# A change to a kernel

A Trainium2 kernel in raw Bass. Each change is traced through the code before it is run; then its result is given, and at the end why.

## The inputs

From the reference program:

~~~python
D_MODEL = 1024
BATCH = 1
SEQ = 512
DEPTH = 2
DN_HEADS = 8
DN_HEAD_DIM = 128
DN_WIDTH = DN_HEADS * DN_HEAD_DIM
DN_CONV = 5
DN_CHUNK = 64
SW_HEADS = 16
SW_KV_HEADS = 4
SW_HEAD_DIM = 64
SW_WINDOW = 128
SW_BLOCK = 128
ROPE_THETA = 10000.0
FFN_HIDDEN = ((8 * D_MODEL // 3 + 255) // 256) * 256
DN_ALPHA = (2.0 * DEPTH) ** 0.25
DN_BETA = (8.0 * DEPTH) ** -0.25
LN_EPS = 1e-5
RMS_EPS = 1e-6
COL_SIZES = (
    3 * DN_WIDTH,
    DN_WIDTH,
    2 * DN_HEADS,
    2 * DN_HEADS,
    SW_HEADS * SW_HEAD_DIM,
    SW_KV_HEADS * SW_HEAD_DIM,
    SW_KV_HEADS * SW_HEAD_DIM,
    2 * D_MODEL,
)
IN_COLS = sum(COL_SIZES)
kernel_name = "hybrid_deltanet_swa_deepnorm_encoder"
_drawn_inputs = setup_inputs
def setup_inputs(seed: int = 0) -> dict:
    key = jax.random.key(seed)
    ks = jax.random.split(key, 20)
    f32 = jnp.float32
    nrm = lambda k, shape, scale: jax.random.normal(k, shape, f32) * scale
    x = jax.random.normal(ks[0], (BATCH, SEQ, D_MODEL), f32)
    w_in = nrm(ks[1], (DEPTH, D_MODEL, IN_COLS), D_MODEL ** -0.5)
    conv_w = nrm(ks[2], (DEPTH, DN_CONV, 3 * DN_WIDTH), DN_CONV ** -0.5)
    a_log = jnp.log(jax.random.uniform(ks[3], (DEPTH, 2, DN_HEADS), f32, 1.0, 16.0))
    dt = jnp.exp(jax.random.uniform(ks[4], (DEPTH, 2, DN_HEADS), f32,
                                    math.log(1e-3), math.log(1e-1)))
    dt_bias = dt + jnp.log(-jnp.expm1(-dt))
    dn_norm_w = 1.0 + nrm(ks[5], (DEPTH, DN_HEAD_DIM), 0.02)
    sinks = nrm(ks[6], (DEPTH, SW_HEADS), 0.5)
    w_branch_a = nrm(ks[7], (DEPTH, DN_WIDTH, D_MODEL), DN_WIDTH ** -0.5)
    w_branch_b = nrm(ks[8], (DEPTH, SW_HEADS * SW_HEAD_DIM, D_MODEL),
                     (SW_HEADS * SW_HEAD_DIM) ** -0.5)
    w_out = nrm(ks[9], (DEPTH, D_MODEL, D_MODEL), D_MODEL ** -0.5 * DN_BETA)
    ln1_g = 1.0 + nrm(ks[10], (DEPTH, D_MODEL), 0.02)
    ln1_b = nrm(ks[11], (DEPTH, D_MODEL), 0.02)
    w_gate_up = nrm(ks[12], (DEPTH, D_MODEL, 2 * FFN_HIDDEN), D_MODEL ** -0.5)
    w_down = nrm(ks[13], (DEPTH, FFN_HIDDEN, D_MODEL), FFN_HIDDEN ** -0.5 * DN_BETA)
    ln2_g = 1.0 + nrm(ks[14], (DEPTH, D_MODEL), 0.02)
    ln2_b = nrm(ks[15], (DEPTH, D_MODEL), 0.02)
    return {"x": x, "w_in": w_in, "conv_w": conv_w, "a_log": a_log,
            "dt_bias": dt_bias, "dn_norm_w": dn_norm_w, "sinks": sinks,
            "w_branch_a": w_branch_a, "w_branch_b": w_branch_b, "w_out": w_out,
            "ln1_g": ln1_g, "ln1_b": ln1_b, "w_gate_up": w_gate_up,
            "w_down": w_down, "ln2_g": ln2_g, "ln2_b": ln2_b}
def setup_inputs(seed=0):
    import zlib
    import numpy as np
    out = dict(_drawn_inputs(seed))
    spreads = {}
    factors = {'dn_norm_w': 8.0, 'sinks': 8.0}
    for name, (base, spread) in spreads.items():
        noise = np.random.default_rng([zlib.crc32(name.encode()), seed]).standard_normal(out[name].shape)
        drawn = base * np.exp(spread * noise) if base else spread * noise
        out[name] = jnp.asarray(drawn.astype(out[name].dtype))
    for name, factor in factors.items():
        out[name] = (out[name] * factor).astype(out[name].dtype)
    return out
~~~

## The kernel

This version passes the check below. Parts that the changes do not touch are left out, as marked.

~~~python
from contextlib import ExitStack
import numpy as np
import concourse.bass as bass
from concourse import mybir
F32 = mybir.dt.float32
F32R = mybir.dt.float32r
BF16 = mybir.dt.bfloat16
F16 = mybir.dt.float16
I32 = mybir.dt.int32
ALU = mybir.AluOpType
ACT = mybir.ActivationFunctionType
AX_X = mybir.AxisListType.X
P = 128
SEQ = 512
D = 1024
DEPTH = 2
CHUNKS = SEQ // P
KT = D // P
# ... lines 19 to 21 left out
GROUPS = 4
HD = 64
GQ = 4
# ... lines 25 to 27 left out
ALPHA = (2.0 * DEPTH) ** 0.25
LN_EPS = 1e-5
RMS_EPS = 1e-6
ATT_SCALE = HD ** -0.5
NEG_BIG = 1.0e30
E_SCALE = 1024.0
# ... lines 34 to 52 left out
C_TRIF = P
C_TRIB = 2 * P
C_ALL = 3 * P
SIDE = [("k", 0), ("k", 1)] + [("q", n) for n in range(KT)] + [("v", 0), ("v", 1)]
ROPED = 2 + KT
FILL = []
# ... lines 59 to 69 stand in the diff
SHARE = dict(zip(SPOTS, (2, 1, 2, 1, 2, 1, 1, 2, 2, 2, 1, 1, 3, 1, 1, 3)))
SHARE_LAST = dict(zip(SPOTS, (2, 2, 2, 2, 2, 2, 2, 2, 3, 2, 2, 2, 3, 0, 0, 0)))
def share(h, spot):
    return (SHARE_LAST if h == HEADS - 1 else SHARE)[spot]
ISSUED = {}
_n = sum(AHEAD)
# ... lines 76 to 79 left out
T_G, T_NEG_CUM, T_EG, T_NEG_EG, T_BETA, T_NEG_BETA = range(6)
SMALL = 8
def trunk(nc, x_in, stream, w_ba, conv_w, a_log, dt_bias, dn_norm, sinks, ln_rows, ln_cols, consts, masks, trig_in, out):
    with ExitStack() as ctx:
        base = [nc.sbuf_base + (-nc.sbuf_base) % 64]
        def place(name, shape, dt, at=None):
            size = int(np.prod(shape[1:])) * (2 if dt in (BF16, F16) else 4)
            if at is None:
                at = base[0]
                base[0] += size + (-size) % 32
            return nc.alloc_sbuf_tensor_at(name, shape, dt, offset=at)
        def sem(name):
            return ctx.enter_context(nc.semaphore(name))
        PS = ctx.enter_context(nc.psum_tensor("PS", [P, 8, 512], F32))
# ... lines 94 to 107 left out
        mx, mn, es, den, rd = (place(f"att_{n}", [P, GQ], F32) for n in range(5))
        id_bf = place("id_bf", [P, P], BF16)
        id_16 = place("id_16", [P, P], F16)
        minus_two = place("minus_two", [P, P], F16)
        neg_bf = [place(f"neg_bf{r}", [P, P], BF16) for r in range(2)]
        cw = place("cw", [P, DEPTH * U_QKV, CONV], F32)
        dn_w = place("dn_w", [P, DEPTH], F32)
        ln_c = place("ln_c", [P, DEPTH * 2, 2, KT], F32)
# ... lines 116 to 121 stand in the diff
        ln_st = place("ln_st", [P, CHUNKS, 12], F32)
        ln_mv = place("ln_mv", [P, CHUNKS, 2], F32)
        ln_rs = place("ln_rs", [P, CHUNKS, 1], F32)
        ln_nm = place("ln_nm", [P, CHUNKS, 1], F32)
        big = base[0]
        KB = 1024
# ... lines 128 to 151 left out
        for r in range(2):
            at = work[0]
            NAl.append(head_buf(f"NAl{r}", blk, F16))
            V.append(head_buf(f"V{r}", blk, F16))
            NAT.append(place(f"NAT{r}", blk, F32, at))
            at = work[0]
            X.append(head_buf(f"X{r}", blk, F16))
            Y.append(head_buf(f"Y{r}", blk, F16))
            TMP.append(place(f"TMP{r}", blk, F32, at))
# ... lines 161 to 174 left out
        kz = place("kz", [P, GROUPS, SEQ], F32, big + 112 * KB)
        pr = place("pr", [P, GQ, 3, P], F32, big + 96 * KB)
        pT = place("pT", [P, 3, 512], F32, big + 102 * KB)
        o_g = place("o_g", [P, CHUNKS, GQ * HD], F32, big + 108 * KB)
# ... lines 179 to 207 left out
        def released(l, p):
            return l * ((len(ORDER) + 1 - p % 2) // 2) + p // 2
# ... lines 210 to 212 left out
        def new_blocks(lev, upper):
            size = 1 << lev
            pairs = [(slice(at, at + size), slice(at + size, at + 2 * size)) for at in range(0, P, 2 * size)]
# ... lines 216 to 223 left out
        ready_bf = sem("ready_bf")
# ... lines 225 to 280 left out
        fill_free = [sem(f"fill_free{p}") for p in range(2)]
# ... lines 282 to 301 left out
        stats_step = sem("stats_step")
        probs = sem("probs")
        den_step = sem("den_step")
        qs_mm = [sem(f"qs_mm{r}") for r in range(2)]
        sink_exp = sem("sink_exp")
        p_turned = sem("p_turned")
# ... lines 308 to 341 left out
        def _(sp):
            for c in range(CHUNKS // 2):
                sp.dma_start(x[:, c, :], x_in[:, c, :]).then_inc(x_loaded[c], 16)
            for l in range(0, DEPTH):
# ... lines 346 to 355 left out
            sp.wait_ge(x_affine, (DEPTH * 2 - 1) * 8 + 2)
            sp.dma_start(out[:, 2, :], x[:, 2, :]).then_inc(stored, 16)
            for half in range(2):
                sp.wait_ge(x_affine, (DEPTH * 2 - 1) * 8 + 5 + half)
# ... lines 360 to 363 left out
        def _(pool):
            for l in range(0, DEPTH):
                def rotate(j):
# ... lines 367 to 374 left out
                    if kind == "q":
                        TT(qx[:, n, :], qx[:, n, :], turned, ALU.add).then_inc(rope_done, 1)
                    else:
                        for half in range(2):
                            part = slice(half * HD, (half + 1) * HD)
                            TT(kz[part, n * 2 + half, :], qx[part, n, :], turned[part], ALU.add).then_inc(rope_done, 1)
                            pool.wait_ge(rope_done, l * (ROPED + 2) + j * 2 + half + 1)
                def split_ba():
# ... lines 383 to 387 left out
                    nc.gpsimd.tensor_tensor(parts[2], parts[0], parts[1].bitcast(F32), ALU.subtract).then_inc(ba_split, 1)
                for u in range(l * UNITS, (l + 1) * UNITS):
# ... lines 390 to 395 left out
                    for n, w in enumerate(parts):
# ... lines 397 to 399 left out
                        nc.gpsimd.tensor_tensor(wl[s][:, w], w_raw[s][:, w], wh[s][:, w].bitcast(F32),
                                                ALU.subtract).then_inc(split_done, 1)
                    f = u % UNITS - U_QKV - SLOTS
                    if 0 <= f < U_FILL and FILL[f][0] in "qk":
                        rotate(SIDE.index(FILL[f]))
                    f = u % UNITS - U_QKV - U_FILL - 2
                    if 0 <= f < KT // 2:
                        for i in (2 * f, 2 * f + 1):
                            pool.wait_ge(oz_hi, l * KT + i + 1)
                            nc.gpsimd.tensor_tensor(ozl[:, i, :], flat(raw[:, i, :, :]), ozh[:, i, :].bitcast(F32),
                                                    ALU.subtract).then_inc(oz_lo, 1)
            pool.wait_ge(ln_loaded, DEPTH * 64)
            for c in (0, 1):
                pool.wait_ge(x_norm, (DEPTH * 2 - 1) * 4 + c + 1)
                nc.gpsimd.tensor_tensor(x[:, c, :], x[:, c, :], ln_g[:], ALU.mult).then_inc(x_affine_pool, 1)
                pool.wait_ge(x_affine_pool, c * 2 + 1)
                nc.gpsimd.tensor_tensor(x[:, c, :], x[:, c, :], ln_b[:], ALU.add).then_inc(x_affine_pool, 1)
        @block.tensor
        def _(pe):
# ... lines 419 to 507 left out
            for l in range(0, DEPTH):
                def qkv_unit(i, s):
                    pe.wait_ge(conv_step, (l * U_QKV + i * 2 + s - 1) * (CONV - 1))
                    feature_unit(unit_ready(l * PAIRS + AT_QKV + i, s), s, xh, xl)
                def qkv_turn(i, s):
                    pe.wait_ge(conv_silu, l * U_QKV + i * 2 + s + 1)
                    for c in range(CHUNKS):
                        ins = nc.tensor.transpose(PS[:, 2 + s, c * P:(c + 1) * P],
                                                  conv_act[s][:, c * P:(c + 1) * P], ident)
                    ins.then_inc(tok_ready, 1)
                feature_pair(l * PAIRS + AT_QKV, l * 16)
                pe.wait_ge(ready_bf, 7)
                pe.wait_ge(ba_split, l * 2 + 2)
                for k in range(KT):
                    ins = product(PS[0:32, 4, :], bah[:, k, :], bal[:, k, :], xh[:, k, :], xl[:, k, :],
                                  k == 0, k == KT - 1)
                ins.then_inc(ba_mm, 1)
                def decay_inputs():
                    pe.wait_ge(baT_ready, l + 1)
                    settle(pe)
                    for c in range(CHUNKS):
                        ins = nc.tensor.transpose(PS[:, 5, c * 32:(c + 1) * 32], baT[:, c * P:(c + 1) * P],
# ... lines 530 to 538 left out
                def fill(count):
                    for p, k in STEPS[filled[0]:filled[0] + count]:
                        kind, n, f = ORDER[p]
                        bank = fill_bank(p)
                        if k == 0:
                            pe.wait_ge(fill_free[p % 2], released(l, p))
# ... lines 545 to 549 left out
                        elif kind == "t":
                            j = SIDE.index(("v", n))
# ... lines 552 to 556 left out
                        else:
                            pair, odd = divmod(AT_FILL * 2 + f, 2)
# ... lines 559 to 613 left out
                def head(h, s, more):
                    n = l * HEADS + h
                    for lev in range(1, 7):
                        for r in range(2):
                            if lev == 1:
                                pe.wait_ge(na_hi, n * 2 + r + 1)
                            pe.wait_ge(y_upd[r], n * 7 + lev)
# ... lines 621 to 624 left out
                        fill(share(h, f"L{lev}"))
                        for r in range(2):
                            if lev == 1 and r == 1:
                                pe.wait_ge(na_lo, n * 2 + 2)
                            pe.wait_ge(v_ready[r], n * 6 + lev)
                            pe.wait_ge(x_upd[r], n * 7 + lev)
# ... lines 631 to 634 left out
                            alone = lev in BLOCK_LEVELS
# ... lines 636 to 729 left out
                def score(n):
                    g, b = divmod(n, CHUNKS)
                    lo, hi = max(b - 1, 0), min(b + 2, CHUNKS)
                    for j in range(hi - lo):
                        masked = lo + j != b
                        for q in range(GQ):
                            ins = mm(PS[:, j, q * P:(q + 1) * P], qx[:, g // 2 * GQ + q, b * P:(b + 1) * P],
                                     kz[:, g, (lo + j) * P:(lo + j + 1) * P], start=q == 0, stop=not masked,
                                     skip_group_check=True)
                        if masked:
                            mask = neg_bf[0 if lo + j < b else 1]
                            ins = mm(PS[:, j, :].rearrange("p (q t) -> p q t", q=GQ), id_bf[:], rows(mask[:]),
                                     start=False, stop=True, skip_group_check=True)
                    ins.then_inc(scores, 1)
                def block_unit(n, first):
                    pair, odd = divmod(AT_ATT * 2 + n, 2)
# ... lines 746 to 761 left out
                for n in range(GROUPS * CHUNKS):
                    g, b = divmod(n, CHUNKS)
                    m = l * GROUPS * CHUNKS + n
                    lo, hi = max(b - 1, 0), min(b + 2, CHUNKS)
                    pe.wait_ge(probs, m * 4 + 4)
                    settle(pe)
                    if b > 0 and n < GROUPS * CHUNKS - 1:
                        score(n + 1)
                    if n == 0:
                        for p in range(2):
                            pe.wait_ge(fill_free[p], released(l + 1, p))
                    for j in range(hi - lo):
                        for q in range(GQ):
                            ins = nc.tensor.transpose(PS[:, 4 + j, q * P:(q + 1) * P], pr[:, q, j, :], ident)
                    ins.then_inc(p_turned, 1)
# ... lines 777 to 786 left out
                    for q in range(GQ):
# ... lines 788 to 816 left out
                if l < DEPTH - 1:
                    turn_normed(l, 1)
        @block.scalar
        def _(act):
            A = nc.scalar.activation
# ... lines 822 to 827 left out
            def store_normed(l, n):
                m = l * 2 + n
                def scaled(k):
# ... lines 831 to 833 left out
                    A(xf[k % 3][:], PS[:, k, :], ACT.Identity, bias=offset, scale=gain).then_inc(xf_act, 1)
# ... lines 835 to 850 left out
            for dst, src in ((cw[:], conv_w), (exp_a[:], a_log.partition_broadcast(P)),
                             (dtb[:], dt_bias.partition_broadcast(P)), (cst[:, P:], consts[:, P:]),
                             (lev_mask[:], masks),
                             (dn_w[:], dn_norm), (snk[:], sinks.partition_broadcast(P))):
# ... lines 855 to 860 left out
            A(exp_a[:], exp_a[:], ACT.Exp).then_inc(ready_bf, 1)
            for l in range(0, DEPTH):
# ... lines 863 to 868 left out
                def fill_out(upto):
                    for p in range(acted[0], upto):
                        kind, n, f = ORDER[p]
                        src = PS[:, fill_bank(p), :]
                        if f is not None:
                            unit_full(l * PAIRS + AT_FILL + f // 2, f % 2)
                        if kind in "zg":
                            nc.scalar.copy(flat(raw[:, n + (HEADS if kind == "g" else 0), :, :]),
                                           src).then_inc(fill_free[p % 2], 1)
                        elif kind == "t":
                            act.wait_ge(v_turned, l * 2 + n + 1)
                            act.wait_ge(rope_done, roped(l, ROPED - 1))
                            act.wait_ge(v_stored, l * 2 + n)
                            nc.scalar.copy(v_tok[:, :, n * P:(n + 1) * P],
                                           src.rearrange("p (c t) -> p c t", c=CHUNKS)).then_inc(v_stored, 1)
                            act.wait_ge(v_stored, l * 2 + n + 1)
                            act.sem_inc(fill_free[p % 2], 1)
                        elif kind in "qkv":
                            j = SIDE.index((kind, n))
                            straight, turned = side_tiles(j)
                            if j >= 2:
                                act.wait_ge(rope_done, roped(l, min(j, ROPED + 1) - 2))
                            elif l > 0:
                                act.wait_ge(x_parked, l * CHUNKS * 16)
                            nc.scalar.copy(straight, src).then_inc(side_raw, 1)
                            act.wait_ge(side_raw, l * len(SIDE) + j + 1)
                            if kind == "v":
                                act.sem_inc(fill_free[p % 2], 1)
                                continue
                            for a in range(4):
                                to, of = (slice(32 * q, 32 * q + 32) for q in (a, a ^ 1))
                                act.dma_start(turned[to], straight[of]).then_inc(side_shift[j % 2], 16)
                    acted[0] = max(acted[0], upto)
                def head_out(i):
# ... lines 903 to 908 stand in the diff
                    act.wait_ge(ba_mm, l * 2 + 1)
                    A(baT[:], PS[0:32, 4, :], ACT.Copy).then_inc(baT_ready, 1)
                def decay_curves():
                    act.wait_ge(gate_dve, l * 19 + 4)
                    A(sm[3][:], sm[2][:], ACT.Exp).then_inc(gate_act, 1)
                def decay_logs():
                    act.wait_ge(gate_dve, l * 19 + 5)
                    A(sm[5][:], sm[4][:], ACT.Ln).then_inc(gate_act, 1)
                    A(sm[9][:], ba[:, :, 0:16], ACT.Sigmoid).then_inc(gate_act, 1)
                def decay_exponents():
                    act.wait_ge(gate_dve, l * 19 + 13)
                    A(tab[:, :, T_EG].rearrange("p h r c -> p h (r c)"),
                      tab[:, :, T_NEG_CUM].rearrange("p h r c -> p h (r c)"), ACT.Exp,
                      scale=-1.0).then_inc(gate_act, 1)
                def key_norms():
                    act.wait_ge(gate_dve, l * 19 + 17)
                    A(rn[:], rn[:], ACT.Sqrt).then_inc(gate_act, 1)
                def conv_centre(i, s):
                    unit_full(l * PAIRS + AT_QKV + i, s)
                    w = cw[:, bass.ds(l * U_QKV + i * 2 + s, 1), MID:MID + 1].rearrange("p a b -> p (a b)")
                    A(conv_acc[s][:], PS[:, s, :], ACT.Copy, scale=w).then_inc(conv_centred, 1)
                def conv_activate(i, s):
                    act.wait_ge(conv_step, (l * U_QKV + i * 2 + s + 1) * (CONV - 1))
                    A(conv_act[s][:], conv_acc[s][:], ACT.Silu).then_inc(conv_silu, 1)
                def keep_tokens(i, s, squares):
                    act.wait_ge(tok_ready, l * U_QKV + i * 2 + s + 1)
                    if squares:
                        act.wait_ge(tok_stored, l * U_QKV + i * 2 + s + 1)
                        for c in range(CHUNKS):
                            A(sq[:, c, :], PS[:, 2 + s, c * P:(c + 1) * P], ACT.Square,
                              accum_out=rn[:, bass.ds(i * 2 + s, 1), c].rearrange("p a -> p a"))
# ... lines 940 to 946 left out
                def front_decays(m, t):
                    for r in range(2):
                        edge = P - 1 if r == 0 else 0
                        act.wait_ge(g_rows, m * 2 + r + 1)
                        A(egl[t][r][:], PS[:, 4 + r, :].rearrange("p (c t) -> p c t", c=CHUNKS)[:, :, edge], ACT.Exp)
                        for c in range(CHUNKS):
                            ins = A(DT[r][:, c, :], PS[:, 4 + r, c * P:(c + 1) * P], ACT.Exp,
                                    bias=ht[t][:, T_NEG_CUM, r, c:c + 1])
# ... lines 955 to 984 left out
                def head(h, s, more):
                    n = l * HEADS + h
                    for lev in range(1, 7):
                        for r in range(2):
                            act.wait_ge(vx_mm[r], n * 6 + lev)
                            if lev in BLOCK_LEVELS:
                                new = PS[:, 3 * r + 2, :].rearrange("p (c t) -> p c t", c=CHUNKS)
                                for a, b in new_blocks(lev, r == 1):
# ... lines 993 to 995 left out
                                copy(X[r][:].rearrange("p c t -> p (c t)"), PS[:, 3 * r + 2, :]).then_inc(x_upd[r], 1)
                        if lev % 2 == 0:
                            fill_out(ISSUED[h, f"L{lev}"])
                        if not more and lev == 1:
                            act.wait_ge(rno_dve, l * 4 + 1)
                            A(rno[:, 0:HEADS - 1, :], rno[:, 0:HEADS - 1, :], ACT.Sqrt).then_inc(rno_act, 1)
# ... lines 1002 to 1007 stand in the diff
                          scale=E_SCALE).then_inc(e_ready[r], 1)
                    if more:
                        front_turned(n + 1, 1 - s)
# ... lines 1011 to 1016 stand in the diff
                            c = chunk[r]
                            act.wait_ge(tr_mm[r], n * 4 + step + 1)
                            if step == 0:
                                act.wait_ge(bdl_done, n * 2 + r + 1)
                            A(VN[r][:], PS[:, r, 2 * P:3 * P], ACT.Copy,
                              scale=ht[s][:, T_BETA, r, c:c + 1]).then_inc(vn_ready[r], 1)
                            if step < CHUNKS - 1:
                                A(VS[r][:], PS[:, r, 2 * P:3 * P], ACT.Copy,
                                  scale=bdl[s][r][:, c:c + 1]).then_inc(vs_ready[r], 1)
                        if step in (1, 2) and not more:
                            fill_out(ISSUED[h, f"S{step - 1}"])
                        if step > 0:
                            for r in range(2):
                                c = chunk[r]
                                act.wait_ge(qs_mm[r], n * 3 + step)
                                A(O1[r][:], PS[:, 2 + r, 0:P], ACT.Copy,
                                  scale=ht[s][:, T_EG, r, c:c + 1]).then_inc(o1_ready[r], 1)
                        if step == 1:
                            if more:
                                front_decays(n + 1, 1 - s)
                            fill_out(ISSUED[h, "S0"])
                            if not more:
                                head_out(6)
                        if step == 2:
                            fill_out(ISSUED[h, "S1"])
                    fill_out(ISSUED[h, "S2"])
                    if more:
                        front_high(n + 1)
                        fill_out(ISSUED[h, "P2"])
                    act.wait_ge(o_sum, (n + 1) * 4)
                    for c in range(CHUNKS):
                        ins = A(raw[:, bass.ds(h + 2 * HEADS, 1), c, :].rearrange("p a t -> p (a t)"),
                                o_dn[:, bass.ds(h, 1), c, :].rearrange("p a t -> p (a t)"), ACT.Square,
                                accum_out=rno[:, bass.ds(h, 1), c].rearrange("p a -> p a"))
                    ins.then_inc(o_ss, 1)
                for i in range(0, HEADS // 2 - 1):
                    head(i * 2, 0, True)
                    head(i * 2 + 1, 1, True)
                head(HEADS - 2, 0, True)
# ... lines 1056 to 1064 stand in the diff
                        act.wait_ge(osw_t, l * KT + g * 2 + t + 1)
                        copy(swh[:, g * 2 + t, :], PS[:, bank, :]).then_inc(osw_hi, 1)
# ... lines 1067 to 1082 stand in the diff
                        unit_full(l * PAIRS + AT_ATT + (n - 1) // 2, (n - 1) % 2)
                        copy(gate_b[:, n - 1, :], PS[:, 3, :]).then_inc(att_free, 1)
                    if n < KT // 2:
                        for i in (2 * n, 2 * n + 1):
                            act.wait_ge(oz_ready, l * KT + i + 1)
                            copy(ozh[:, i, :], flat(raw[:, i, :, :])).then_inc(oz_hi, 1)
                    act.wait_ge(p_turned, m + 1)
                    copy(pT[:, 0, :], PS[:, 4, :]).then_inc(pT_act, 1)
                    if n == KT - 1:
                        for j in range(KT):
                            A(gate_a[:, j, :], gate_a[:, j, :], ACT.Sigmoid).then_inc(gate_sig, 1)
                group_out(GROUPS - 1)
                act.wait_ge(scores, (l + 1) * GROUPS * CHUNKS)
                for c in range(CHUNKS):
                    act.dma_start(x[:, c, :], (x_in if l == 0 else x_park)[:, c, :]).then_inc(x_back, 16)
                for j in range(KT):
                    A(gate_b[:, j, :], gate_b[:, j, :], ACT.Sigmoid).then_inc(gate_sig, 1)
                act.wait_ge(o_scaled, (l + 1) * GROUPS * CHUNKS)
                if l < DEPTH - 1:
                    act.wait_ge(pv_mm, (l + 1) * GROUPS * CHUNKS)
# ... lines 1103 to 1113 left out
                def normed(n):
                    m = l * 2 + n
                    for c in range(CHUNKS):
                        act.wait_ge(ln_var, m * 4 + c + 1)
                        A(ln_rs[:, c, :], ln_rs[:, c, :], ACT.Sqrt).then_inc(ln_sqrt, 1)
                        act.wait_ge(ln_factor, m * 8 + c * 2 + 2)
                        w = slice(0, D if c < CHUNKS - 1 else D // 2)
                        A(x[:, c, w], x[:, c, w], ACT.Identity, bias=ln_nm[:, c, :],
                          scale=ln_rs[:, c, :]).then_inc(x_norm, 1)
                normed(0)
                store_normed(l, 0)
                for i in range(0, FT // 2):
                    for j in range(2):
                        n = (l * 11 + i) * 2 + j
                        unit_full(l * PAIRS + AT_GU + i * 2 + j, 0)
                        A(sg[j][:], PS[:, 2 * j, :], ACT.Silu).then_inc(ff_silu, 1)
                        act.wait_ge(ff_h, n + 3)
                        A(hh[:, bass.ds(i * 2 + j, 1), :].rearrange("p a t -> p (a t)"), hf[j][:],
                          ACT.Copy).then_inc(ff_hi, 1)
                if l == DEPTH - 1:
                    norm_rows(l, 1)
                normed(1)
                if l < DEPTH - 1:
                    store_normed(l, 1)
        @block.vector
        def _(dve):
            TT = nc.vector.tensor_tensor
            TS = nc.vector.tensor_scalar
            STT = nc.vector.scalar_tensor_tensor
            def store_lo(hi_done, base_count, hi, lo, done):
                for k in range(KT):
                    dve.wait_ge(hi_done, base_count + k + 1)
                    TT(lo[:, k, :], PS[:, k, :], hi[:, k, :].bitcast(F32), ALU.subtract).then_inc(done, 1)
            def unit_full(pair, s):
                dve.wait_ge(unit_done, pair * 2 + s + 1)
            store_lo(x_hi, 0, xh, xl, x_lo)
            dve.wait_ge(small_loaded, 16 * SMALL)
            nc.vector.tensor_copy(id_bf[:], ident).then_inc(ready_bf, 1)
            nc.vector.tensor_copy(id_16[:], ident).then_inc(ready_bf, 1)
            TS(minus_two[:], ident, -2.0, None, ALU.mult).then_inc(ready_bf, 1)
# ... lines 1154 to 1162 stand in the diff
                dve.wait_ge(x_t, m * 8 + 16)
                dve.wait_ge(x_norm, m * 4 + 4)
                dve.wait_ge(x_norm_tail, m + 1)
                TT(x[:, c, :], x[:, c, :], ln_g[:], ALU.mult).then_inc(x_affine, 1)
            def output_offset(l, n, c):
                m = l * 2 + n
                dve.wait_ge(x_affine, m * 8 + c + 1)
                TT(x[:, c, :], x[:, c, :], ln_b[:], ALU.add).then_inc(x_affine, 1)
            for l in range(0, DEPTH):
# ... lines 1172 to 1175 left out
                bias = dtb[:, bass.ds(l * 16, 16)].unsqueeze(1).broadcast_to([P, CHUNKS, 16])
                ea = exp_a[:, bass.ds(l * 16, 16)].unsqueeze(1).broadcast_to([P, CHUNKS, 16])
                def decay_inputs():
                    dve.wait_ge(ba_mm, l * 2 + 2)
                    link(nc.vector.tensor_copy(ba[:].rearrange("p c n -> p (c n)"), PS[:, 5, 0:128]), 1)
                    link(TT(sm[0][:], ba[:, :, 16:32], bias, ALU.add), 2)
                    link(TS(sm[1][:], sm[0][:], -1.0, None, ALU.mult), 3)
                    link(TT(sm[2][:], sm[0][:], sm[1][:], ALU.min), 4)
                def decay_rates():
                    dve.wait_ge(gate_act, l * 5 + 1)
                    link(TS(sm[4][:], sm[3][:], 1.0, None, ALU.add), 5)
                    link(STT(sm[6][:], sm[4][:], 1.0, sm[3][:], ALU.subtract, ALU.subtract), 6)
# ... lines 1188 to 1190 left out
                    link(TT(sm[5][:], sm[5][:], sm[7][:], ALU.subtract), 9)
                    nc.vector.scalar_tensor_tensor(sm[1][:], sm[0][:], 0.0, sm[5][:], ALU.max,
                                                   ALU.add).then_inc(gate_pre, 1)
                    dve.wait_ge(gate_pre, l + 1)
                    link(TT(sm[8][:], sm[1][:], ea, ALU.mult), 10)
                def decay_tables():
                    for r in range(2):
                        ins = TS(tab[:, :, T_G, r, :].rearrange("p h c -> p c h"), sm[8][:, :, r * 8:(r + 1) * 8], -1.0,
# ... lines 1199 to 1201 left out
                    for r in range(2):
                        ins = TS(tab[:, :, T_NEG_CUM, r, :].rearrange("p h c -> p c h"),
# ... lines 1204 to 1207 left out
                    for kind, sign in ((T_BETA, 1.0), (T_NEG_BETA, -1.0)):
                        for r in range(2):
                            ins = TS(tab[:, :, kind, r, :].rearrange("p h c -> p c h"), sm[9][:, :, r * 8:(r + 1) * 8],
                                     sign, None, ALU.mult)
                        link(ins, 14 + (kind == T_NEG_BETA))
                def decay_signs():
                    dve.wait_ge(gate_act, l * 5 + 4)
                    link(TS(tab[:, :, T_NEG_EG].rearrange("p h r c -> p h (r c)"),
                            tab[:, :, T_EG].rearrange("p h r c -> p h (r c)"), -1.0, None, ALU.mult), 16)
                def key_norms():
                    dve.wait_ge(tok_stored, l * U_QKV + 2 * HEADS + 1)
                    link(TS(rn[:], rn[:], RMS_EPS, None, ALU.add), 17)
                def key_scales():
                    dve.wait_ge(gate_act, l * 5 + 5)
                    link(nc.vector.reciprocal(rn[:], rn[:]), 18)
                    link(TS(rn[:, 0:HEADS, :], rn[:, 0:HEADS, :], float(P) ** -0.5, None, ALU.mult), 19)
# ... lines 1224 to 1254 left out
                def conv_pair(i):
                    for s in range(2):
                        tile = l * U_QKV + i * 2 + s
                        dve.wait_ge(conv_centred, tile + 1)
                        for step, tap in enumerate((0, 1, 3, 4)):
# ... lines 1260 to 1264 left out
                            STT(conv_acc[s][:, lo:hi], PS[:, s, lo + d:hi + d], w, conv_acc[s][:, lo:hi], ALU.mult,
                                ALU.add).then_inc(conv_step, 1)
                for g in range(GROUPS):
# ... lines 1268 to 1291 left out
                def fill_out(upto):
                    for p in range(timed[0], upto):
                        kind, n, f = ORDER[p]
                        src = PS[:, fill_bank(p), :]
                        if kind in "qk":
                            j = SIDE.index((kind, n))
                            dve.wait_ge(trig_loaded, l * 16 + 16)
                            dve.wait_ge(side_raw, l * len(SIDE) + j + 1)
                            if j >= 2:
                                dve.wait_ge(rope_done, roped(l, j - 2))
                            TT(qx[:, n, :], src, trig[:, 0, :], ALU.mult).then_inc(rope_cos, 1)
                            dve.wait_ge(rope_cos, l * ROPED + j + 1)
                            dve.sem_inc(fill_free[p % 2], 1)
                        elif kind == "o":
                            dve.wait_ge(on_turned, l * HEADS + n + 1)
                            dve.wait_ge(z_silu, l * HEADS + n + 1)
                            z = flat(raw[:, n, :, :])
                            STT(z, src, dn_w[:, l:l + 1], z, ALU.mult, ALU.mult).then_inc(oz_ready, 1)
                            dve.wait_ge(oz_ready, l * HEADS + n + 1)
                            dve.sem_inc(fill_free[p % 2], 1)
                    timed[0] = max(timed[0], upto)
                def head(h, s, more):
# ... lines 1314 to 1316 left out
                    def output(step):
                        for r in range(2):
# ... lines 1319 to 1327 left out
                            TT(o if step < CHUNKS // 2 else OT[r][:], PS[:, 2 + r, P:2 * P], O1[r][:],
                               ALU.add).then_inc(o_out[r], 1)
                        if step >= CHUNKS // 2:
                            for r in range(2):
# ... lines 1332 to 1334 left out
                                TT(o, o, OT[r][:], ALU.add).then_inc(o_sum, 1)
                    for lev in range(1, 7):
                        for r in range(2):
                            dve.wait_ge(v_mm[r], n * 6 + lev)
                            if lev == 1:
                                dve.wait_ge(y_upd[r], n * 7 + 1)
                            TT(V[r][:], bank(3 * r), rows(y_mask[r][lev]), ALU.mult).then_inc(v_ready[r], 1)
                        if lev == 1:
                            for r in range(2):
                                dve.wait_ge(na_hi, n * 2 + r + 1)
                                TT(NAl[r][:], bank(4 + r), NAh[r][:], ALU.subtract).then_inc(na_lo, 1)
                        for r in range(2):
                            dve.wait_ge(xv_mm[r], n * 6 + lev)
                            if lev in BLOCK_LEVELS:
                                for a, b in new_blocks(lev, r == 0):
                                    ins = nc.vector.tensor_copy(Y[r][a, :, b], bank(3 * r + 1)[a, :, b])
                                ins.then_inc(y_upd[r], 1)
                            else:
                                TT(Y[r][:], bank(3 * r + 1), Y[r][:], ALU.add).then_inc(y_upd[r], 1)
                        if lev in (3, 5):
                            fill_out(ISSUED[h, f"L{lev - 1}"])
                        if not more and lev == 1:
                            dve.wait_ge(o_ss, l * HEADS + HEADS - 1)
                            TS(rno[:, 0:HEADS - 1, :], rno[:, 0:HEADS - 1, :], 1.0 / P, RMS_EPS, ALU.mult,
                               ALU.add).then_inc(rno_dve, 1)
                        if not more and lev == 2:
# ... lines 1361 to 1364 left out
                    fill_out(ISSUED[h, "L6"])
                    for r in range(2):
                        dve.wait_ge(y_fix[r], n + 1)
                        STT(YF[r][:], bank(3 * r), 1.0 / E_SCALE, Y[r][:], ALU.mult, ALU.add).then_inc(y_done[r], 1)
                    for step in range(CHUNKS):
                        for r in range(2):
                            c = step if r == 0 else CHUNKS - 1 - step
                            if step > 0:
                                dve.wait_ge(ks_mm[r], n * 3 + step)
                                STT(R[r][:], PS[:, r, 0:P], ht[s][:, T_NEG_EG, r, c:c + 1], value(c), ALU.mult,
                                    ALU.add).then_inc(r_ready[r], 1)
                        if step > 0:
                            output(step - 1)
                        if step >= 2 and more:
                            fill_out(ISSUED[h, ("E", "S0")[step - 2]])
                        if step >= 1 and not more:
                            fill_out(ISSUED[h, f"S{step - 1}"])
# ... lines 1382 to 1385 left out
                        if step < CHUNKS - 1:
                            for r in range(2):
# ... lines 1388 to 1391 left out
                                else:
                                    dve.wait_ge(s_ready[r], n * 3 + step)
                                    STT(S[r][step % 2][:], S[r][(step - 1) % 2][:], egl[s][r][:, c:c + 1],
                                        PS[:, r, P:2 * P], ALU.mult,
                                        ALU.add).then_inc(s_ready[r], 1)
# ... lines 1397 to 1399 left out
                        front_start(n + 1, 1 - s)
                    fill_out(ISSUED[h, "P2" if more else "S2"])
                for i in range(0, HEADS // 2 - 1):
                    head(i * 2, 0, True)
                    head(i * 2 + 1, 1, True)
                head(HEADS - 2, 0, True)
                head(HEADS - 1, 1, False)
                dve.wait_ge(o_ss, (l + 1) * HEADS)
                TS(rno[:, HEADS - 1, :], rno[:, HEADS - 1, :], 1.0 / P, RMS_EPS, ALU.mult, ALU.add).then_inc(rno_dve, 1)
                fill_out(ORDER.index(("o", 3, None)))
                dve.wait_ge(rno_act, l * 2 + 2)
                nc.vector.reciprocal(rno[:, HEADS - 1, :], rno[:, HEADS - 1, :]).then_inc(rno_dve, 1)
                def stats(n):
                    g, b = divmod(n, CHUNKS)
                    m = l * GROUPS * CHUNKS + n
                    lo, hi = max(b - 1, 0), min(b + 2, CHUNKS)
                    sinks_of = snk[:, l * 16 + g * GQ:l * 16 + (g + 1) * GQ]
# ... lines 1417 to 1427 stand in the diff
                        dve.wait_ge(osw_hi, l * KT + i + 1)
                        dve.wait_ge(oz_lo, (l + 1) * KT)
                        TT(swl[:, i, :], PS[:, bk, :], swh[:, i, :].bitcast(F32), ALU.subtract).then_inc(osw_lo, 1)
                def branch_a(i):
                    dve.wait_ge(gate_sig, l * 2 * KT + i + 1)
                    unit_full(l * PAIRS + AT_ATT + (KT + i) // 2, i % 2)
                    TT(gate_a[:, i, :], gate_a[:, i, :], PS[:, 3, :], ALU.mult).then_inc(att_free, 1)
                stats(0)
                fill_out(len(ORDER))
                for n in range(GROUPS * CHUNKS):
# ... lines 1438 to 1443 stand in the diff
                    dve.wait_ge(den_step, m * 2 + 1)
                    nc.vector.reciprocal(rd[:], den[:]).then_inc(den_step, 1)
                    if b == 0 and g > 0:
# ... lines 1447 to 1454 stand in the diff
                    ins.then_inc(pT_dve, 1)
                    if b == 0:
                        stats(n + 1)
                    dve.wait_ge(den_step, m * 2 + 2)
                    dve.wait_ge(pv_mm, m + 1)
                    TT(o_g[:, b, :].rearrange("p (q k) -> p q k", q=GQ),
                       PS[:, 7, 0:GQ * HD].rearrange("p (q k) -> p q k", q=GQ), cols(rd[:], HD),
                       ALU.mult).then_inc(o_scaled, 1)
                branch_a(KT - 1)
                group_out(GROUPS - 1)
                for i in range(KT):
# ... lines 1466 to 1471 left out
                    TT(gate_b[:, i, :], gate_a[:, i, :], gate_b[:, i, :], ALU.add).then_inc(mg_sum, 1)
                    dve.wait_ge(mg_hi, n + 1)
                    TT(mgl[:, i, :], gate_b[:, i, :], mgh[:, i, :].bitcast(F32), ALU.subtract).then_inc(mg_lo, 1)
                def norm(n):
                    m = l * 2 + n
                    final = m == DEPTH * 2 - 1
                    def summed(c):
# ... lines 1479 to 1482 left out
                        STT(halves, halves, ALPHA, PS[:, 2 * c:2 * c + 2, :], ALU.mult, ALU.add).then_inc(ln_sum, 1)
                    def summed_half(half):
# ... lines 1485 to 1489 left out
                        STT(x[:, 3, w], x[:, 3, w], ALPHA, PS[:, 6 + half, :], ALU.mult, ALU.add).then_inc(ln_sum, 1)
# ... lines 1491 to 1497 left out
                    def variance(c):
# ... lines 1499 to 1502 left out
                        TS(ln_rs[:, c, :], ln_mv[:, c, 1:2], LN_EPS, None, ALU.add).then_inc(ln_var, 1)
                    def factors(c):
# ... lines 1505 to 1507 left out
                        TS(ln_nm[:, c, :], ln_mv[:, c, 0:1], ln_rs[:, c, :], -1.0, ALU.mult,
# ... lines 1509 to 1523 left out
                    TS(x[:, 3, 512:], x[:, 3, 512:], ln_mv[:, 3, 0:1], ln_rs[:, 3, :], ALU.subtract,
                       ALU.mult).then_inc(x_norm_tail, 1)
                    if final:
# ... lines 1527 to 1530 left out
                        TT(x[:, 2, :], x[:, 2, :], ln_b[:], ALU.add).then_inc(x_affine, 1)
# ... lines 1532 to 1538 left out
                        for half in range(2):
                            w = slice(half * 512, (half + 1) * 512)
                            dve.wait_ge(x_affine, m * 8 + 4 - half)
                            TT(x[:, 3, w], x[:, 3, w], ln_b[:, w], ALU.add).then_inc(x_affine, 1)
                        return
                    def scaled(k):
# ... lines 1545 to 1547 left out
                        TS(xf[k % 3][:], PS[:, k, :], gain, offset, ALU.mult, ALU.add).then_inc(xf_dve, 1)
                    def low_part(k):
                        dve.wait_ge(x_hi, m * 8 + 8 + k + 1)
                        TT(xl[:, k, :], xf[k % 3][:], xh[:, k, :].bitcast(F32), ALU.subtract).then_inc(x_lo, 1)
# ... lines 1552 to 1575 left out
                for i in range(0, FT // 2):
                    for j in range(2):
# ... lines 1578 to 1584 left out
                        TT(lo, hf[j][:], hi.bitcast(F32), ALU.subtract).then_inc(ff_lo, 1)
# ... lines 1586 to 1602 left out
def kernel(x, w_in, conv_w, a_log, dt_bias, dn_norm_w, sinks, w_branch_a, w_branch_b, w_out,
# ... lines 1604 to 1609 left out
    for l in range(DEPTH):
# ... lines 1611 to 1616 left out
        for n in range(KT):
            first = n // GQ * 2 * GQ + n % GQ
            tiles["q", n] = feature_tiles(heads[:, [first, first + GQ]].reshape(D, P))[0]
# ... lines 1620 to 1622 left out
        units.append(np.stack([tiles[key] for key in FILL]))
# ... lines 1624 to 1630 left out
    stream = np.concatenate(units).reshape(DEPTH, PAIRS, 2, P, 1024)
# ... lines 1632 to 1634 left out
    arrays = {
        "x_in": np.asarray(x).reshape(CHUNKS, P, D).transpose(1, 0, 2),
        "stream": stream,
        "w_ba": w_in[:, :, 4096:4128].reshape(DEPTH, KT, P, 32).transpose(0, 2, 1, 3),
        "conv_w": np.asarray(conv_w).reshape(DEPTH, CONV, U_QKV, P).transpose(3, 0, 2, 1).reshape(P, DEPTH * U_QKV, CONV),
# ... lines 1640 to 1644 left out
        "ln_cols": np.stack([np.asarray(a) for a in (ln1_g, ln1_b, ln2_g, ln2_b)], axis=1).reshape(
            DEPTH * 2, 2, KT, P).transpose(3, 0, 1, 2),
# ... lines 1647 to 1657 left out
~~~

## The check

Each version is built for the chip and then run in the instruction-level simulator with its race detector on. The run must end, and the outputs must be finite and agree with the reference within bounds. A version can fail by a data race, a semaphore race, a deadlock, NaN or inf, wrong values, a read of memory that it has not written, or a refusal by the build. The simulator fills memory that was never written with NaN and refuses most reads of bytes that still belong to an earlier tile. The race detector takes semaphore waits and drains, with what follows from them, as order. Queue order serves between TensorE's matmuls and transposes, except in the row-tile case below; on another engine it does not order a compute instruction's write after an earlier compute instruction's read, whatever the distance. It also counts as data races, when nothing orders them, two engines on one PSUM bank and 32-partition quadrant, reads included; two matmuls from different row tiles of one tiling mode into one bank and quadrant; and two Pool instructions in which different Q7 cores both read or both write the same 16 partitions, the cores being counted from each operand's start partition. A wait on an engine's compute instruction covers its earlier compute instructions. Most reads of SBUF or PSUM bytes last written under another tensor's name are refused, padding included.

## Change 1, to the kernel above

~~~diff
--- before.py
+++ after.py
@@ -59,11 +59,11 @@
 for _h in range(0, HEADS, 2):
     _a, _b, _c = SIDE[_h // 2 * 3:_h // 2 * 3 + 3]
     FILL += [("z", _h), ("g", _h), _a, _b, ("z", _h + 1), ("g", _h + 1), _c]
+FILL[-7:] = [("z", 6), ("g", 6), ("q", 7), ("z", 7), ("g", 7), ("v", 0), ("v", 1)]
 ORDER = [(kind, n, f) for f, (kind, n) in enumerate(FILL)]
 _at = {(kind, n): p for p, (kind, n, f) in enumerate(ORDER)}
-ORDER = (ORDER[:_at["v", 0] + 1] + [("o", 0, None), ORDER[_at["z", 7]], ("t", 0, None), ("o", 1, None), ("o", 2, None),
-       ORDER[_at["g", 7]], ("o", 3, None), ("o", 4, None), ORDER[_at["v", 1]], ("o", 5, None), ("o", 6, None),
-       ("t", 1, None), ("o", 7, None)])
+ORDER = (ORDER[:_at["v", 0]] + [("o", 0, None), ORDER[_at["v", 0]], ("o", 1, None), ("o", 2, None), ("t", 0, None),
+       ("o", 3, None), ("o", 4, None), ORDER[_at["v", 1]], ("o", 5, None), ("o", 6, None), ("t", 1, None), ("o", 7, None)])
 STEPS = [(p, k) for p, (kind, n, f) in enumerate(ORDER) for k in range(1 if f is None else KT)]
 SPOTS = ("L1", "L2", "L3", "L4", "L5", "L6", "E", "T", "F", "S0", "S1", "S2", "S3", "P1", "P2", "P3")
 AHEAD = (2, 4)
@@ -116,6 +116,7 @@
         exp_a = place("exp_a", [P, DEPTH * 16], F32)
         dtb = place("dtb", [P, DEPTH * 16], F32)
         snk = place("snk", [P, DEPTH * 16], F32)
+        neg_snk = place("neg_snk", [P, DEPTH * 16], F32)
         tab = place("tab", [P, HEADS, 6, 2, CHUNKS], F32)
         rn = place("rn", [P, 2 * HEADS, CHUNKS], F32)
         rno = place("rno", [P, HEADS, CHUNKS], F32)
@@ -903,6 +904,7 @@
                     for c in range(CHUNKS):
                         ins = A(o_dn[:, i, c, :], o_dn[:, i, c, :], ACT.Copy, scale=rno[:, i, c:c + 1])
                     ins.then_inc(on_ready, 1)
+                def z_out(i):
                     z = flat(raw[:, i, :, :])
                     A(z, z, ACT.Silu).then_inc(z_silu, 1)
                 def decay_inputs():
@@ -1002,6 +1004,7 @@
                         if not more and lev > 1:
                             act.wait_ge(rno_dve, l * 4 + 2)
                             head_out(lev - 2)
+                            z_out(lev - 2)
                     for r in range(2):
                         act.wait_ge(e_mm[r], n + 1)
                         A(V[r][:].rearrange("p c t -> p (c t)"), PS[:, 3 * r, :], ACT.Copy,
@@ -1011,6 +1014,8 @@
                         fill_out(ISSUED[h, "E"])
                     else:
                         head_out(5)
+                        for i in (5, 6, 7):
+                            z_out(i)
                     for step in range(CHUNKS):
                         chunk = (step, CHUNKS - 1 - step)
                         for r in range(2):
@@ -1056,9 +1061,22 @@
                 head(HEADS - 1, 1, False)
                 act.wait_ge(rno_dve, l * 4 + 3)
                 A(rno[:, HEADS - 1, :], rno[:, HEADS - 1, :], ACT.Sqrt).then_inc(rno_act, 1)
-                fill_out(ORDER.index(("o", 5, None)))
+                def probabilities(n):
+                    g, b = divmod(n, CHUNKS)
+                    m = l * GROUPS * CHUNKS + n
+                    nb = min(b + 2, CHUNKS) - max(b - 1, 0)
+                    act.wait_ge(stats_step, m * 3 + 2)
+                    if n > 0:
+                        act.wait_ge(p_turned, m)
+                        act.wait_ge(den_step, m * 2)
+                    for q in range(GQ):
+                        A(pr[:, q, 0:nb, :], PS[:, 0:nb, q * P:(q + 1) * P], ACT.Exp, bias=mn[:, q:q + 1],
+                          scale=ATT_SCALE, accum_out=den[:, q:q + 1]).then_inc(probs, 1)
+                    act.wait_ge(stats_step, m * 3 + 3)
+                    A(es[:], es[:], ACT.Exp).then_inc(sink_exp, 1)
                 act.wait_ge(rno_dve, l * 4 + 4)
                 head_out(HEADS - 1)
+                probabilities(0)
                 fill_out(len(ORDER))
                 def group_out(g):
                     for t, bank in ((0, 2), (1, 6)):
@@ -1067,16 +1085,8 @@
                 for n in range(GROUPS * CHUNKS):
                     g, b = divmod(n, CHUNKS)
                     m = l * GROUPS * CHUNKS + n
-                    nb = min(b + 2, CHUNKS) - max(b - 1, 0)
-                    act.wait_ge(stats_step, m * 4 + 3)
                     if n > 0:
-                        act.wait_ge(p_turned, m)
-                        act.wait_ge(den_step, m * 2)
-                    for q in range(GQ):
-                        A(pr[:, q, 0:nb, :], PS[:, 0:nb, q * P:(q + 1) * P], ACT.Exp, bias=mn[:, q:q + 1],
-                          scale=ATT_SCALE, accum_out=den[:, q:q + 1]).then_inc(probs, 1)
-                    act.wait_ge(stats_step, m * 4 + 4)
-                    A(es[:], es[:], ACT.Exp).then_inc(sink_exp, 1)
+                        probabilities(n)
                     if b == 0 and g > 0:
                         group_out(g - 1)
                     if 1 <= n <= KT:
@@ -1154,9 +1164,10 @@
             for r in range(2):
                 TS(neg_bf[r][:], tri[r], 1.0, NEG_BIG, ALU.subtract, ALU.mult).then_inc(ready_bf, 1)
             nc.vector.memset(ln_rs[:], 0.0).then_inc(ready_bf, 1)
+            TS(neg_snk[:], snk[:], -1.0, None, ALU.mult).then_inc(ready_bf, 1)
             for s in range(2):
                 dve.sem_inc(ff_h, 1)
-            dve.wait_ge(ready_bf, 7)
+            dve.wait_ge(ready_bf, 8)
             def output_gain(l, n, c):
                 m = l * 2 + n
                 dve.wait_ge(ln_loaded, m * 32 + 32)
@@ -1417,11 +1428,11 @@
                     dve.wait_ge(scores, m + 1)
                     nc.vector.tensor_reduce(mx[:], PS[:, 0:hi - lo, :].rearrange("p j (q t) -> p q j t", q=GQ),
                                             mybir.AxisListType.XY, ALU.max).then_inc(stats_step, 1)
-                    dve.wait_ge(stats_step, m * 4 + 1)
-                    STT(mx[:], mx[:], ATT_SCALE, sinks_of, ALU.mult, ALU.max).then_inc(stats_step, 1)
-                    dve.wait_ge(stats_step, m * 4 + 2)
-                    TS(mn[:], mx[:], -1.0, None, ALU.mult).then_inc(stats_step, 1)
-                    TT(es[:], sinks_of, mx[:], ALU.subtract).then_inc(stats_step, 1)
+                    dve.wait_ge(stats_step, m * 3 + 1)
+                    STT(mn[:], mx[:], -ATT_SCALE, neg_snk[:, l * 16 + g * GQ:l * 16 + (g + 1) * GQ], ALU.mult,
+                        ALU.min).then_inc(stats_step, 1)
+                    dve.wait_ge(stats_step, m * 3 + 2)
+                    TT(es[:], sinks_of, mn[:], ALU.add).then_inc(stats_step, 1)
                 def group_out(g):
                     for t, bk in ((0, 2), (1, 6)):
                         i = g * 2 + t
@@ -1438,6 +1449,8 @@
                     g, b = divmod(n, CHUNKS)
                     m = l * GROUPS * CHUNKS + n
                     lo, hi = max(b - 1, 0), min(b + 2, CHUNKS)
+                    if n > KT:
+                        branch_a(n - 1 - KT)
                     dve.wait_ge(probs, m * 4 + 4)
                     dve.wait_ge(sink_exp, m + 1)
                     TT(den[:], den[:], es[:], ALU.add).then_inc(den_step, 1)
@@ -1447,8 +1460,6 @@
                         group_out(g - 1)
                     if b > 0 and n < GROUPS * CHUNKS - 1:
                         stats(n + 1)
-                    if n > KT:
-                        branch_a(n - 1 - KT)
                     dve.wait_ge(p_turned, m + 1)
                     for j in range(1, hi - lo):
                         ins = nc.vector.tensor_copy(pT[:, j, :], PS[:, 4 + j, :])
~~~

### Trace

1. Hunks in order.
- `FILL[-7:]` and `ORDER` permute the last fill units. The streams, `fill_bank(p)`, `fill_free[p%2]` and `ISSUED` follow.
- `neg_snk` is a new SBUF tile [128, 32] F32.
- `head_out` is split: `z_out(i)` holds the Silu of `raw[:, i]` and the `z_silu` increment.
- ACT calls `z_out(lev - 2)` at levels 2 to 6, then `z_out` 5, 6, 7 after the E step.
- ACT's `fill_out(ORDER.index(("o", 5, None)))` goes. `probabilities(0)` runs before the last `fill_out`.
- `ready_bf` gets one more increment, and DVE's wait becomes 8.
- `stats` increments `stats_step` three times instead of four, and `mn` is made directly.
- `branch_a` moves earlier in the DVE loop.

2. New order, by hand. FILL's tail is z6 21, g6 22, q7 23, z7 24, g7 25, v0 26, v1 27. ORDER is 0..25 unchanged from FILL, then o0 26, v0 27, o1 28, o2 29, t0 30, o3 31, o4 32, v1 33, o5 34, o6 35, t1 36, o7 37. That is 38 entries as before, with f increasing. `units.append(np.stack([tiles[key] for key in FILL]))` packs by FILL, so each unit receives its own weights. Pool's `rotate` of q7 stays at f = 23.

3. `stats_step`: tensor_reduce, STT and TT give 3 per m. The waits are `m * 3 + 1`, `m * 3 + 2`, and on ACT `+2` and `+3`. The arithmetic is mn = min(-s·max, -sink) = -max(s·max, sink), and es = sink + mn, equal to the old value. The counts and the values agree. `mn` is rewritten at n+1 only after `probs` m*4+4, waited for in the DVE loop, so its ACT readers are done.

4. `neg_snk`: `TS(neg_snk[:], snk[:], -1.0, None, ALU.mult)` follows `dve.wait_ge(small_loaded, 16 * SMALL)`, and `snk` is among those loads. DVE then waits `ready_bf` 8 before any `stats`. All operands lie in SBUF; the write precedes the read. This closes. The growth is 128 bytes per partition.

5. Who else waits on `ready_bf`? The increments are: DVE id_bf, id_16, minus_two, two neg_bf, ln_rs memset, and now neg_snk, making seven; ACT's `A(exp_a[:], exp_a[:], ACT.Exp).then_inc(ready_bf, 1)` makes eight. The tensor queue still has `pe.wait_ge(ready_bf, 7)`.
- Before the change, 7 was the total, so only the full set could meet it.
- Now 7 is met by all seven DVE increments without ACT's, or by ACT's and the first six of DVE.
- Is ACT's Exp ordered against DVE's last increment? DVE's printed waits before `neg_snk` are `x_hi` inside `store_lo` and `small_loaded`; neither is produced by the Exp. The Exp has no printed wait on `ready_bf`.
- The engines are unsynchronised, so both sets are possible. That is a wait that different increments can meet. The values PE needs (id_bf, id_16, minus_two, neg_bf) are probably present either way, but the check names this a failure by itself. It is met in layer 0, before the decay products.

6. `z_out(7)` at the last head: is z7 copied by then? Steps issued before head 7 are 6 + 7·26 = 188. L1 to L6 add 12, giving 200 = 25·8, so p = 24 is complete exactly at L6, where ACT runs `fill_out(ISSUED[h, "L6"])`. The lines building ISSUED are left out; completed positions is the reading that lets the passing kernel run, since a half-issued unit would stall ACT at L2 while PE needs ACT's level-3 X at level 4.
- The Silu then reads bytes ACT itself copied some fourteen instructions earlier, with no printed wait that covers the copy: the next reuse of that fill bank is p = 26, in S0. This is a possible second fault, weaker because the check speaks explicitly only of a write after a read.

7. ACT's removed `fill_out`: which releases went with it? SHARE_LAST by S2 gives 188 + 25 = 213 steps; v0 holds steps 209..216, so it is incomplete at `fill_out(ISSUED[h, "S2"])`, and still one step short after S3 (216 issued).
- After the last head ACT waits `rno_dve, l * 4 + 4`, and only later runs `fill_out(len(ORDER))`, which would release v0.
- DVE makes that fourth `rno_dve` after `fill_out(ORDER.index(("o", 3, None)))`, upto 31, which includes o2 at p = 29 and waits `on_turned`.
- PE at p = 29 waits `fill_free[1]` for `released(l, 29)` = l·19 + 14. The fourteenth odd entry is p = 27, v0, released by ACT.
- So ACT waits for DVE, DVE for PE, PE for ACT: a cycle, at the end of layer 0's last head. In the old order p = 27 was t0, step 209, released by S2.

8. `branch_a` earlier: `gate_sig` and `unit_full` guard it, and it increments `att_free`. At n = 9 it handles i = 0, whose sigmoid is issued at n = 7. The PE lines 746 to 761 that use `att_free` are left out; nothing printed contradicts the move.

9. Weighing. Two faults stand on printed lines: the PE wait of 7 against eight increments from two engines, and the cycle through v0, `rno_dve` and o2. The first is reached at start-up of layer 0, long before the second, and needs no particular schedule to be ambiguous. The forecast is therefore a semaphore race reported first, with the deadlock as the main alternative should the detector let that wait through.

Verdict before the run: it fails with a semaphore race (chance of passing: 4 in 100).

### Result

The version failed with a semaphore race.

~~~text
SemaphoreRace: PE (I-2594) waits for semaphore $109 ready_bf >= 7, which can be met by DVE (I-21002) (incremented it to 1), DVE (I-21003) (incremented it to 2), DVE (I-21004) (incremented it to 3), DVE (I-21005) (incremented it to 4), DVE (I-21006) (incremented it to 5), DVE (I-21007) (incremented it to 6), DVE (I-21008) (incremented it to 7) and also by DVE (I-21002) (incremented it to 1), DVE (I-21003) (incremented it to 2), DVE (I-21004) (incremented it to 3), DVE (I-21005) (incremented it to 4), DVE (I-21006) (incremented it to 5), DVE (I-21007) (incremented it to 6), Activation (I-17829) (incremented it to 8): on hardware the wait may pass after either.
~~~

## Trying a fix

Step 5 found it: I-21002 to I-21008 are the seven DVE increments, Activation I-17829 the Exp on `exp_a`, and PE I-2594 waits for 7 of eight; the `neg_snk` increment made that ambiguous. PE must count 8. Step 7's hidden cycle needs ACT to release `v0` before `rno_dve`.

~~~diff
--- before.py
+++ after.py
@@ -518,5 +518,5 @@
                     ins.then_inc(tok_ready, 1)
                 feature_pair(l * PAIRS + AT_QKV, l * 16)
-                pe.wait_ge(ready_bf, 7)
+                pe.wait_ge(ready_bf, 8)
                 pe.wait_ge(ba_split, l * 2 + 2)
                 for k in range(KT):
@@ -1075,4 +1075,5 @@
                     act.wait_ge(stats_step, m * 3 + 3)
                     A(es[:], es[:], ACT.Exp).then_inc(sink_exp, 1)
+                fill_out(ORDER.index(("o", 4, None)))
                 act.wait_ge(rno_dve, l * 4 + 4)
                 head_out(HEADS - 1)
~~~

Eight is the total, so only the full set meets the wait. ACT now drains `v0` and `t0`, positions 27 and 30, before the fourth `rno_dve`; their inputs need only releases that DVE makes earlier, and `probabilities(0)` still precedes the last drain. The risks are left-out waits on `ready_bf`, the unprinted place of the first `score`, the early write of `pr` over shared bytes, and the Silu of `z7` soon after its copy. Chance of passing: 66 in 100.

The patched version failed with a data race.

~~~text
RaceCondition: Single-core race (core 0)
READ(raw_90) without proper synchronization with prior op WRITE(raw_90) which is Activation instruction #655, but this READ is only synchronized with Activation instructions through #647.
Prior Instruction I-18881 : ACT TensorCopy wait:S[unit_done]>=49 out=[dt.float32@raw_90_set+3584:[[12288, 128], [1, 512]]] in=[dt.float32@PS_set+3072:[[4096, 128], [1, 512]]]  update:S[fill_free0]++1
Current Instruction I-18898 : ACT Activation out=[dt.float32@raw_90_set+3584:[[12288, 128], [1, 512]]] in=[dt.float32@raw_90_set+3584:[[12288, 128], [1, 512]], 0, 1, 0] func=ActivationFunctionType.Silu  update:S[z_silu]++1
~~~

### A second try, on top of the first

The message about `ready_bf` is gone and a fault it hid shows; the run does not yet judge the drain added for `v0`. Activation I-18881, instruction #655, copies PSUM to `raw` at element 3584, which is 7 times 512, so z7, and raises `fill_free0`. Activation I-18898 is the Silu on those bytes, raising `z_silu`; it is ordered only through #647. Step 6 suspected this pair. Position 24 is full at L6, where `fill_out(ISSUED[h, "L6"])` copies it, and the change's `for i in (5, 6, 7):` runs `z_out(7)` right after the E step without a wait on that copy. A repair must put a wait that covers the copy, or an explicit drain, between the two. Position 24 makes the thirteenth even release, so `released(l, 26)` is the count. Position 26 releases only after PE has waited for the same count, so no other increment can stand in.

~~~diff
--- before.py
+++ after.py
@@ -1015,4 +1015,5 @@
                     else:
                         head_out(5)
+                        act.wait_ge(fill_free[0], released(l, 26))
                         for i in (5, 6, 7):
                             z_out(i)
~~~

The wait covers the copy of z7 and every earlier compute instruction of ACT, and the increment it counts was issued by ACT itself before this point, so it cannot stall. The copies of z5 and z6 are earlier still, and their Silus passed. Untested remain the end of the head, where `v0` and `t0` are now drained before `probabilities(0)`, the bytes under `pr`, and the left-out users of `att_free` after the move of `branch_a`. Chance of passing: 69 in 100.

The patched version passed the check.

The run confirms the three edits together; no chip run was made. The waits on `ready_bf` and `fill_free[0]` cure the two reported faults. The added `fill_out` gives back part of the removed drain, to position 32 instead of 34, so less of it follows `probabilities(0)`. No run showed that it was needed: "Step 7's hidden cycle" is stated as fact, but rests on the left-out `ISSUED` lines and tensor fill calls. The first try's reason that the inputs of `v0` and `t0` "need only releases that DVE makes earlier" is too narrow. Before `t0` the tensor queue passes o2, which waits for ACT's own release of `v0`; the added `fill_out` makes that release before it reaches `t0`. ACT's copy of `t0` also waits for `rope_done` from Pool.

## Why change 1 failed

Two faults of the failing version were reported. The first breaks the check's rule, as its message states it, that one wait must not be met by different increments. Before the change the count waited for was the total, so only the full set met it.

The second showed in the first try's run: a read of bytes that the same engine wrote needs a wait or drain that covers the write, unless other order covers it. Queue order between the copy of z7 and its Silu did not serve on ACT. The change set this off by making the Silu of z7 run after level 6. Before it, z7 stood at position 26 and its Silu came in `head_out(7)`, behind the wait for the fourth `rno_dve`. DVE makes that increment after its work on o1, position 28, and PE starts o1 only after it has waited for the release that the copy of z7 makes, so that wait covered the copy.

On a chip, harm from the first fault is unlikely. Either set named in the message holds the first six DVE increments, so `id_bf`, `id_16`, `minus_two` and both `neg_bf` are written. The missing item is `neg_snk` or the Exp of `exp_a`, and the printed readers of both are on DVE, which waits for 8. Some tensor lines are left out, and no chip run was made.

The trace in hindsight. Step 5 decided the first result, and both of its sets are in the message. Step 6, which called its fault weaker, found the second: the first try's run reported the unwaited Silu of z7, and its place right behind the copy bears out the count of 200 steps at L6. Recounted: 188, 200, 213 and 216 steps, v0 at 209..216, `released` l·19 + 14, 38 entries in `ORDER`.

Step 7 follows from the printed waits if `ISSUED` counts completed positions and the tensor queue issues no more steps than `SHARE_LAST` gives before the head ends. Those lines are left out. Both tries carried the earlier drain, so their runs leave open whether the failing version would have hung. Step 9 was therefore wrong to say that the cycle stands on printed lines. It also dropped the Silu of z7 from its forecast and named the deadlock as the main alternative, although that Silu comes before the end of the head in ACT's program. The patched version ended, so with the drain there is no such cycle.

To carry over. When an instruction that increments a shared start-up semaphore is added, recount its increments over all engines and compare every engine's wait with the new total. A wait left at the old total can be met by more than one set if the last increments come from unordered engines. When a reader is moved closer to the write it reads on the same engine, look for the wait that covered the write before, and supply one if it is no longer there.
